# A change to a kernel

A Trainium2 kernel in raw Bass. Each change is traced through the code before it is run; then its result is given, and at the end why.

## The inputs

From the reference program:

~~~python
D_MODEL = 1024
BATCH = 1
SEQ = 512
DEPTH = 2
DEC_BATCH = 1
DEC_SEQ = 32
PAST_LEN = 256
CHUNK = 64
Q_BLOCK = 128
N_MEM = 256
MEM_HEADS = 4
MEM_HEAD = D_MODEL // MEM_HEADS
MEM_SCALE = MEM_HEAD ** -0.5
RG_WIDTH = D_MODEL // 4
RG_BLOCKS = 4
RG_BLOCK = RG_WIDTH // RG_BLOCKS
CONV_W = 4
LRU_C = 8.0
RW_HEADS = 4
RW_HEAD = 64
RW_WIDTH = RW_HEADS * RW_HEAD
RW_DECAY_LORA = 32
RW_A_LORA = 32
RW_G_LORA = 64
RW_IN = 3 * RW_WIDTH + RW_DECAY_LORA + RW_A_LORA + RW_G_LORA
RW_SPLITS = [RW_WIDTH, 2 * RW_WIDTH, 3 * RW_WIDTH, 3 * RW_WIDTH + RW_DECAY_LORA,
             3 * RW_WIDTH + RW_DECAY_LORA + RW_A_LORA]
GN_EPS = 64e-5
L2_EPS = 1e-12
MLA_HEADS = 8
QK_NOPE = 64
QK_ROPE = 32
V_HEAD = 64
Q_LORA = 256
KV_LORA = 128
MLA_IN = Q_LORA + KV_LORA + QK_ROPE
MLA_WIDTH = MLA_HEADS * V_HEAD
MLA_SCALE = (QK_NOPE + QK_ROPE) ** -0.5
ROPE_BASE = 10000.0
MIX_IN = 2 * RG_WIDTH + RW_IN + MLA_IN
MIX_SPLITS = [RG_WIDTH, 2 * RG_WIDTH, 2 * RG_WIDTH + RW_IN]
EPS = 1e-6
~~~

The reference program's inputs, by name, type and shape:

~~~text
x_prompt: float32 [1, 512, 1024]
x_sample: float32 [1, 32, 1024]
state_rg_conv: float32 [2, 1, 3, 256]
state_rg_h: float32 [2, 1, 256]
state_rw_shift: float32 [2, 1, 896]
state_rw_wkv: float32 [2, 1, 4, 64, 64]
cache_mla_ckv: float32 [2, 1, 256, 128]
cache_mla_krope: float32 [2, 1, 256, 32]
cache_mem_k: float32 [2, 1, 256, 4, 256]
cache_mem_v: float32 [2, 1, 256, 4, 256]
mem_prompt: float32 [1, 256, 1024]
norm_mix: float32 [2, 1024]
w_in: float32 [2, 1024, 1824]
rg_conv_w: float32 [2, 4, 256]
rg_conv_b: float32 [2, 256]
rg_wa: float32 [2, 4, 64, 64]
rg_ba: float32 [2, 256]
rg_wx: float32 [2, 4, 64, 64]
rg_bx: float32 [2, 256]
rg_lambda: float32 [2, 256]
rw_mu: float32 [2, 896]
rw_w0: float32 [2, 256]
rw_w2: float32 [2, 32, 256]
rw_a0: float32 [2, 256]
rw_a2: float32 [2, 32, 256]
rw_g2: float32 [2, 64, 256]
rw_k_k: float32 [2, 256]
rw_k_a: float32 [2, 256]
rw_r_k: float32 [2, 4, 64]
rw_gn_w: float32 [2, 256]
rw_gn_b: float32 [2, 256]
mla_q_norm: float32 [2, 256]
mla_kv_norm: float32 [2, 128]
mla_w_uq: float32 [2, 256, 8, 96]
mla_w_uk: float32 [2, 128, 8, 64]
mla_w_uv: float32 [2, 128, 8, 64]
w_out: float32 [2, 1024, 1024]
norm_mem: float32 [2, 1024]
norm_mem_kv: float32 [2, 1024]
mem_w_q: float32 [2, 1024, 4, 256]
mem_w_k: float32 [2, 1024, 4, 256]
mem_w_v: float32 [2, 1024, 4, 256]
mem_w_o: float32 [2, 4, 256, 1024]
norm_ffn: float32 [2, 1024]
ffn_w1: float32 [2, 1024, 4096]
ffn_w2: float32 [2, 4096, 1024]
norm_final: float32 [1024]
~~~

## The kernel

This version passes the check below. Parts that the changes do not touch are left out, as marked.

~~~python
import numpy as np
import concourse.bass as bass
from concourse import mybir
from contextlib import ExitStack
DEPTH, SEQ, DEC, PAST, D = 2, 512, 32, 256, 1024
T = SEQ + DEC
HALF = T // 2
KT = D // 128
MEM, MHEADS = 256, 4
RG_COLS, CONV = 2, 4
RGW = (CONV - 1) + SEQ + (CONV - 1) + DEC
XCW = RGW - (CONV - 1)
# ... lines 13 to 15 left out
CH = 64
# ... lines 17 to 20 left out
HEADS, NOPE, ROPE = 8, 64, 32
# ... lines 22 to 24 left out
KEYS = T + PAST
# ... lines 26 to 50 left out
for _name, _w in (("ident", 128), ("ones", 128), ("bones", 128), ("mask2", 256), ("lev", 7 * CH),
                  ("id64", CH), ("cos", T), ("sin", T), ("reset", FR), ("maskk", SEQ), ("g_final", 8)):
# ... lines 53 to 55 left out
IN = ["x6", "g0", "g1", "x2", "x3", "x0", "x1", "gate0", "gate1", "cq0", "cq1", "ckv", "x4", "x5", "kr"]
# ... lines 57 to 72 left out
    eng = EVAC_ENGINE[STREAM[tile][0]]
    return eng, layer * EVAC_PER_LAYER[eng] + sum(
        EVAC_ENGINE[t[0]] == eng and t in EVACUATED for t in STREAM[:tile + 1])
OUTS = [("y_out", (128, 8, T)), ("last_out", (DEPTH, 128, 30)), ("wkv_out", (DEPTH, 128, 2, 2, 64)),
# ... lines 77 to 84 stand in the diff
        USES.append(("p", 5 * (_h + 1) + _b))
MUNITS = [(h, b) for h in range(MHEADS) for b in range(5)]
MEM_STEPS = [("", 0)] * 18
for _u, (_h, _b) in enumerate(MUNITS):
    MEM_STEPS += [("score", _u), ("turn", _u - 1) if _u else ("", 0),
                  ("weigh", 4 * (_h - 1) + _b) if _h and _b < 4 else ("", 0)] + [("", 0)] * (_b == 4)
MEM_STEPS += [("turn", len(MUNITS) - 1)] + [("weigh", 4 * MHEADS - 4 + _i) for _i in range(4)]
DIVIDES = {_i + 2: _n for _i, (_kind, _n) in enumerate(MEM_STEPS) if _kind == "score"}
def chunks_of(g):
    return (0, 1) if g < NG - 1 else (0,)
LANES = [list(range(0, NG - 1, 2)), [NG - 1] + list(range(1, NG - 1, 2))]
def lane_of(g):
    return int(g in LANES[1])
def _rec_steps():
    lanes = []
    for groups in LANES:
        lane = []
        for g in groups:
            lane += [("tokens", g, 0), ("score_l", g, 0), ("score_m", g, 0), ("merge", g, 0)]
            for b in range(1, LEVELS):
                lane += [("cross", g, b), ("merge", g, b)]
            lane += [("solve", g, 0), ("blocks", g, 0)] + [("state", g, c) for c in chunks_of(g)]
        lanes.append(lane)
    alone = len(lanes[1]) - len(lanes[0]) - 3
    lanes[1], first = lanes[1][alone:], lanes[1][:alone]
    slots = [("factor", 0, i) for i in range(FACTOR_STEPS)] + first
    for pair in zip(*lanes):
        slots += pair
    return slots + lanes[1][-3:], FACTOR_STEPS + alone
# ... lines 114 to 120 stand in the diff
    for i in range(len(REC_STEPS)):
        order += "r"
        if i < FACTOR_STEPS:
            order += ("", "aaa", "aaa", "a", "a")[i]
# ... lines 125 to 130 left out
    return order + "a" * (ATT_STEPS - order.count("a"))
TURNS = _turns()
PER_LAYER = {
# ... lines 134 to 139 left out
    "decay_cum": 1, "decay_exp": 1, "factors": 1,
    "tok_T": NG, "tok_out": NG, "score_l": NG, "score_l_out": NG, "score_m": NG, "score_m_out": NG,
    "cross": (LEVELS - 1) * NG, "cross_out": (LEVELS - 1) * NG, "merge": LEVELS * NG, "merge_out": LEVELS * NG,
    "mv": NG, "mv_out": NG, "solve": NG, "solve_out": NG, "blocks": NG, "blocks_out": NG,
# ... lines 144 to 151 stand in the diff
}
def build(nc, wall, lw_d, vec_d, cst_d, x_d, mem_d, mks_d, mvs_d, outs):
    F32, F32R = mybir.dt.float32, mybir.dt.float32r
    ALU = mybir.AluOpType
# ... lines 156 to 158 left out
    with ctx:
# ... lines 160 to 166 left out
        def carve(at, limit, **shapes):
            got = []
            for name, shape in shapes.items():
                col[name] = at
                got.append(place(name, at, (128,) + shape, F32)[(slice(None),) * (len(shape) + 1)])
# ... lines 172 to 176 left out
        xT, hT, ring, lw, vec, derv, cst, rs, stat, last_rows, mrs = carve(
# ... lines 178 to 185 left out
        xs, kk, cq, ckv, kr, rg, gate, raw, ell, bneg, aq, ak, aP, aPT = carve(
# ... lines 187 to 204 left out
        LG, MG, XX, P, TK, BK = ([a, b] for a, b in zip(ctx0, ctx1))
# ... lines 206 to 217 left out
        def C(name, a, b, rows=slice(0, 128)):
            return cst[rows, CST[name] + a:CST[name] + b]
        def V(l, name, i=0):
            return vec[:, l, VEC[name] + i:VEC[name] + i + 1]
        def W(name, a, b, rows=slice(0, 128)):
            return lw[rows, LW[name] + a:LW[name] + b]
        def bc(ap, n):
            return ap.unsqueeze(1).to_broadcast([ap.shape[0], n, ap.shape[-1]])
        def plain(ap):
            return ap.bitcast(F32)
        def pair(ap, n=2):
            return ap.rearrange("p (a b) -> p a b", a=n)
        ident, ones, bones = (C(n, 0, 128) for n in ("ident", "ones", "bones"))
        rows_of = [slice(0, 64), slice(64, 128)]
# ... lines 232 to 237 left out
        def bank(i, a=0, b=512):
            return PS[:, i * 512 + a:i * 512 + b]
# ... lines 240 to 253 left out
        before = dict(sq_ready=8, sq_added=7, rms_sum=1, rms_rstd=1)
        def at(l, name, i=1):
            return before.get(name, 0) + l * PER_LAYER[name] + i
        def tile_no(l, st, i=0):
            return l * NT + TILE[(st, i)]
        def wait_tile(e, l, st, i):
            e.wait_ge(pe_done, tile_no(l, st, i) + 1)
        def wait_evac(e, l, st, i):
# ... lines 262 to 290 stand in the diff
            mine = [step for step in REC_STEPS if step[0] == kind]
# ... lines 292 to 297 stand in the diff
            left = list(programs)
            while left:
                left = [p for p in left if next(p, "end") != "end"]
        def values_bank(l, i):
# ... lines 302 to 306 left out
        def _(e):
# ... lines 308 to 320 left out
            for k in range(8):
                e.wait_ge(y_ready, k + 1)
                e.dma_start(outs["y_out"][:, k, :], hT[:, k, :]).then_inc(stored["y"], 16)
            e.wait_ge(stored["y"], 16 * 8)
        @block.gpsimd
        def _(e):
# ... lines 327 to 336 left out
            for l in range(DEPTH):
# ... lines 338 to 345 left out
                e.tensor_copy(pair(last_rows[:, 26:30]), rh[:, :, SEQ - 1:T:DEC]).then_inc(s["rows_kept"], 1)
                for c, a in ((0, SEQ), (3, RGW - 3)):
                    e.tensor_copy(pair(last_rows[:, 14:26])[:, :, c:c + 3], rg[:, :, a:a + 3])
                wait_evac(e, l, "in", IN.index("x5"))
# ... lines 350 to 359 left out
                e.wait_ge(s["state_out"], at(l, "state_out", nth("state", NG - 1)))
# ... lines 361 to 387 left out
        def _(e):
            def mm(out, a, b, start=True, stop=True):
                return e.matmul(out, lhsT=a, rhs=b, start=start, stop=stop)
# ... lines 391 to 401 left out
            def beside_in(l, i):
                if i == 0:
                    rms(3 * l)
                elif i in (2, 3):
# ... lines 406 to 412 left out
                    rows = slice(32 * m, 32 * m + 32)
# ... lines 414 to 444 left out
            def dense_steps(l, st, group=None, h_from=0):
                for i in range(*((0, {"in": N_IN}.get(st, 8)) if group is None else (8 * group, 8 * group + 8))):
# ... lines 447 to 482 left out
                    if (st, i) == ("out", 1) and l == 0:
                        e.wait_ge(msq_added, 7)
                        mm(bank(6, 0, MEM), ones, msq[:, 0, :]).then_inc(mem_sum, 1)
# ... lines 486 to 490 left out
            for l in range(DEPTH):
                dense(l, "in", h_from=0)
                def part(out, a, b, start=True):
                    return e.matmul(out, lhsT=a, rhs=b, start=start, stop=True, skip_group_check=True)
                def tokens(g):
                    x, n = lane_of(g), 64 * len(chunks_of(g))
                    cols = slice(GRP * g, GRP * g + n)
                    e.wait_ge(s["factors"], at(l, "factors"))
                    i = LANES[x].index(g)
                    if i:
                        p = LANES[x][i - 1]
                        e.wait_ge(s["y_out"], at(l, "y_out", nth("state", p, chunks_of(p)[-1])))
                    for t in range(2):
                        e.transpose(bank(2 * x, 128 * t, 128 * t + 128)[0:n, :], xs[:, 4 + t, cols], ident)
                        e.transpose(bank(2 * x, 256 + 128 * t, 384 + 128 * t)[0:n, :], afr[:, 0, t, cols], ident)
                        e.transpose(bank(2 * x + 1, 128 * t, 128 * t + 128)[0:n, :], be[:, t, cols], ident)
                        last = e.transpose(bank(2 * x + 1, 256 + 128 * t, 384 + 128 * t)[0:n, :], ke[:, t, cols],
                                           ident)
                    last.then_inc(s["tok_T"], 1)
                def quads(g):
                    return [(h, c) for h, c in ((0, 0), (1, 1), (0, 1), (1, 0)) if c in chunks_of(g)]
                def score_l(g):
                    x = lane_of(g)
                    e.wait_ge(s["tok_out"], at(l, "tok_out", nth("tokens", g)))
                    for t in range(2):
                        for h, c in quads(g):
                            f = frames(g, c)
                            part(bank(2 * x + h, 128 * t, 128 * t + 128)[rows_of[c], :], bf[rows_of[h], t, f],
                                 afr[rows_of[h], :, t, f])
# ... lines 520 to 526 stand in the diff
                    x = lane_of(g)
                    e.wait_ge(s["score_l_out"], at(l, "score_l_out", nth("score_l", g)))
                    for t in range(2):
                        for h, c in quads(g):
                            f = frames(g, c)
                            last = part(bank(2 * x + h, 128 * t, 128 * t + 128)[rows_of[c], :], kf[rows_of[h], t, f],
                                        afr[rows_of[h], :, t, f])
                    last.then_inc(s["score_m"], 1)
                def cross(g, b):
                    x = lane_of(g)
                    e.wait_ge(s["merge_out"], at(l, "merge_out", nth("merge", g, b - 1)))
# ... lines 538 to 564 stand in the diff
                            for h in range(2):
                                for c in chunks_of(g):
                                    r, v = rows_of[c], 2 * t + h
                                    last = part(bank(2 * x + 1, 256 + 64 * v, 320 + 64 * v)[r, :],
                                                MG[x][r, 2 * h + t, 0:64], TK[x][r, 0, 64 * v:64 * v + 64])
                        last.then_inc(s["mv"], 1)
                def solve(g):
                    x = lane_of(g)
                    e.wait_ge(s["merge_out"], at(l, "merge_out", nth("merge", g, LEVELS - 1)))
                    e.wait_ge(s["mv_out"], at(l, "mv_out", nth("solve", g)))
                    for t in range(2):
                        for h in range(2):
                            for c in chunks_of(g):
                                r, v = rows_of[c], 2 * t + h
                                last = part(bank(2 * x, 128 * v, 128 * v + 128)[r, :], XX[x][r, 1, 2 * h + t, :],
                                            TK[x][r, 1:3, 64 * v:64 * v + 64])
                    last.then_inc(s["solve"], 1)
                def blocks(g):
                    x = lane_of(g)
                    e.wait_ge(s["solve_out"], at(l, "solve_out", nth("solve", g)))
                    WY = TK[x][:, 1:3, :].rearrange("p a (b n) -> p (a b) n", b=2)
                    for t in range(2):
                        for i, (h, c) in enumerate(quads(g)):
                            r, v, w = rows_of[c], 2 * t + h, 2 * h + t
                            o = bank(2 * x + c)[rows_of[h], :]
                            tok = [m[r, 64 * v:64 * v + 64] for m in (TK[x][:, 0, :], BK[x][:, 0, :], BK[x][:, 1, :])]
                            V, B, Ke = tok
                            part(o[:, 128 + 64 * t:192 + 64 * t], Ke, V, t == 0)
                            part(o[:, 64 * t:64 * t + 64], WY[r, v, 0:64], B, False)
                            part(o[:, 256 + 64 * t:320 + 64 * t], WY[r, v, 0:64], LG[x][r, w, 64:128], False)
                            part(o[:, 384 + 64 * t:448 + 64 * t], V, MG[x][r, w, 64:128], False)
# ... lines 596 to 602 left out
                def state(g, c):
                    x, n = lane_of(g), 2 * g + c
                    e.wait_ge(s["blocks_out"], at(l, "blocks_out", nth("blocks", g)))
                    if 0 < n < NCH - 1:
                        e.wait_ge(s["state_out"], at(l, "state_out", nth("state", (n - 1) // 2, (n - 1) % 2)))
# ... lines 608 to 616 left out
                def recurrence():
                    for kind, g, b in REC_STEPS:
# ... lines 619 to 634 left out
                        yield
                    yield from group_norm()
                def group_norm():
# ... lines 638 to 640 left out
                    yield
# ... lines 642 to 644 left out
                    yield
                    e.wait_ge(s["gn_rstd"], at(l, "gn_rstd"))
                    for t in range(2):
                        last = halves(Q(t), W("low", 128 * t, 128 * t + 128, rows_of[1]), xs[64:128, 6, 0:T])
                    last.then_inc(s["g_out"], 1)
                    yield
                def project(n):
# ... lines 652 to 675 stand in the diff
                        nk = 128 * b + 128
                        mm(o[:, 0:nk], aq[0:MKD, h % 2, 128 * b:128 * b + 128],
                           ak[0:MKD, h % 2, 0:nk]).then_inc(s["a_score"], 1)
                    else:
                        mm(o[0:DEC, 0:KEYS - SEQ], aq[0:QKD, h % 2, SEQ:T],
                           ak[0:QKD, h % 2, SEQ:KEYS]).then_inc(s["a_score"], 1)
                def turn(u):
                    h, b = UNITS[u]
                    e.wait_ge(s["a_norm"], at(l, "a_norm", u + 1))
                    if u:
                        e.wait_ge(s["a_T_out"], at(l, "a_T_out", u))
                    if b < 4:
                        for j in range(b + 1):
                            last = e.transpose(bank(6, 128 * j, 128 * j + 128),
                                               aP[:, u % 2, 128 * j:128 * j + 128], ident)
                    else:
                        e.transpose(bank(6, 0, DEC)[0:DEC, :], aP[0:DEC, u % 2, 0:DEC], ident[0:DEC, 0:DEC])
                        for j in range(2):
                            last = e.transpose(bank(6, 128 * j + 128, 128 * j + 128 + DEC),
                                               aP[0:DEC, u % 2, DEC + 128 * j:DEC + 128 * j + 128],
                                               ident[0:DEC, 0:DEC])
                    last.then_inc(s["a_T"], 1)
                def weigh(u):
                    h, b = UNITS[u]
                    e.wait_ge(s["a_T_out"], at(l, "a_T_out", u + 1))
                    if u >= 1:
# ... lines 702 to 713 stand in the diff
                                      aPT[:, u % 2, 128 * j + 128:128 * j + 128 + DEC], False, j == 1)
# ... lines 715 to 721 stand in the diff
                        score(u)
                        if u:
                            turn(u - 1)
                        yield
                        if h + 1 < HEADS:
                            project(5 * (h + 1) + b)
                        if u >= 2:
                            weigh(u - 2)
                        yield
                    turn(len(UNITS) - 1)
                    weigh(len(UNITS) - 2)
                    yield
                    weigh(len(UNITS) - 1)
                e.wait_ge(s["ckv_n"], at(l, "ckv_n"))
                e.wait_ge(s["bonus"], at(l, "bonus", 2))
                for kind, n in USES[:9]:
                    if kind == "p":
                        project(n)
                        continue
                    src = ckv[:, 128 * n:128 * n + (128 if n < 4 else DEC)] if n < 5 else \
                        W("ckv", 128 * (n - 5), 128 * (n - 4))
                    wait_bank(e, l, ("v", n))
                    mm(bank(bank_of(("v", n)))[0:src.shape[-1], :], src, W("uv", 0, 512)).then_inc(s["v_mm"], 1)
# ... lines 745 to 750 left out
                def attention_mem():
                    for kind, n in MEM_STEPS:
                        if kind == "score":
# ... lines 754 to 761 left out
                            m = 128 if b < 4 else DEC
                            keys = mkp if b < 4 else mks
                            for j in range(2):
                                last = mm(bank(4 + u % 2, 0, MEM)[0:m, :], mq[:, 2 * h + j, 128 * b:128 * b + m],
# ... lines 766 to 796 left out
        def _(e):
            steps = 0
            def act(out, in_, f, **kw):
                return e.activation(out, in_, f, **kw)
# ... lines 801 to 805 left out
            def split(n):
# ... lines 807 to 809 left out
                act(wH[:, n % SPLIT], ring[:, n % RING], ACT.Copy).then_inc(w_hi, 1)
# ... lines 811 to 824 left out
            def scaled_hi(l, gain, k):
                act(hH[:, k, :], xT[:, k, :], ACT.Copy, scale=V(l, gain, k)).then_inc(s["h_hi"], 1)
            def mixed_hi(src, k):
                act(hH[:, k, :], src[:, k, :], ACT.Copy).then_inc(s["h_hi"], 1)
# ... lines 829 to 837 left out
            for l in range(DEPTH):
                for i in range(N_IN):
# ... lines 840 to 888 left out
                    elif i == 12:
                        wait_evac(e, l, "in", IN.index("ckv"))
                        act(lat_sq[:, 0:2, :], cq, ACT.Square)
                        act(lat_sq[:, 2, :], ckv, ACT.Square).then_inc(s["lat_sq"], 1)
# ... lines 893 to 897 left out
                def decays():
                    e.wait_ge(s["decay_cum"], at(l, "decay_cum"))
                    act(decay.rearrange("p n t -> p t n"),
                        Lc.rearrange("p t (n i) -> p t n i", i=CH)[:, :, :, CH - 1], ACT.Exp, scale=-1.0)
# ... lines 902 to 905 left out
                def tokens_out(g):
                    x, r = lane_of(g), live(g)
                    e.wait_ge(s["tok_T"], at(l, "tok_T", nth("tokens", g)))
                    act(TK[x][r, 0:2, :], pair(bank(2 * x))[r], ACT.Copy)
                    act(BK[x][r], pair(bank(2 * x + 1))[r], ACT.Copy).then_inc(s["tok_out"], 1)
# ... lines 911 to 920 stand in the diff
                    x, r = lane_of(g), live(g)
                    e.wait_ge(s["solve"], at(l, "solve", nth("solve", g)))
                    act(TK[x][r, 1:3, :], pair(bank(2 * x))[r], ACT.Copy).then_inc(s["solve_out"], 1)
                def recurrence():
                    for kind, g, b in REC_STEPS:
                        if kind == "factor" and b == 2:
# ... lines 927 to 933 left out
                        yield
                    yield from group_norm()
                def group_norm():
                    e.wait_ge(s["gn_mean"], at(l, "gn_mean"))
                    act(ell[:, :, 0:T], yrw[:, :, 0:T], ACT.Square).then_inc(s["gn_sq"], 1)
                    yield
# ... lines 940 to 944 left out
                    yield
                    yield
                    e.wait_ge(stored["wkv"], 32 * (l + 1))
                    split(tile_no(l, "out", 0))
                    split(tile_no(l, "out", 1))
                    yield
                def nope_out(n):
# ... lines 952 to 958 stand in the diff
                def keys_out(n):
# ... lines 960 to 967 stand in the diff
                    h, b = UNITS[u]
                    e.wait_ge(s["a_T"], at(l, "a_T", u + 1))
                    if b < 4:
                        last = act(aPT[:, u % 2, 0:128 * b + 128], bank(6, 0, 128 * b + 128), ACT.Copy)
                    else:
                        act(aPT[0:DEC, u % 2, 0:DEC], bank(6, 0, DEC)[0:DEC, :], ACT.Copy)
                        last = act(pair(aPT[:, u % 2, 128:384])[:, :, 0:DEC],
                                   pair(bank(6, 128, 384))[:, :, 0:DEC], ACT.Copy)
                    last.then_inc(s["a_T_out"], 1)
                def head_out(u):
                    h, b = UNITS[u]
# ... lines 979 to 988 stand in the diff
                        n, nk = (128, 128 * b + 128) if b < 4 else (DEC, KEYS - SEQ)
                        e.wait_ge(s["a_max"], at(l, "a_max", u + 1))
                        act(aP[0:n, u % 2, 0:nk], bank(bank_of(("s", u)), 0, nk)[0:n, :], ACT.Exp, scale=MLA_SCALE,
                            bias=stat[0:n, 18 + u % 2:19 + u % 2],
                            accum_out=stat[0:n, 20 + u % 2:21 + u % 2]).then_inc(s["a_exp"], 1)
                        if u:
# ... lines 995 to 1001 stand in the diff
                    turned_out(len(UNITS) - 1)
                    head_out(len(UNITS) - 2)
                    yield
                    head_out(len(UNITS) - 1)
                e.wait_ge(s["rows_kept"], at(l, "rows_kept", 2))
                for kind, j in USES[:9]:
                    if kind == "p":
                        keys_out(j)
                        continue
                    if j == 5:
                        e.wait_ge(s["rg_done"], at(l, "rg_done"))
                    n = DEC if j == 4 else 128
                    e.wait_ge(s["v_mm"], at(l, "v_mm", j + 1))
                    act(values(j)[0:n, :], bank(bank_of(("v", j)))[0:n, :], ACT.Copy).then_inc(s["v_out"], 1)
# ... lines 1016 to 1018 left out
                e.wait_ge(s["a_o"], at(l, "a_o", 40))
                for k in range(8):
                    mixed_hi(hT if k >= 2 else rgo, k)
                for i in range(8):
# ... lines 1023 to 1033 left out
                    if i == 5:
                        e.wait_ge(s["mem_scaled"], at(l, "mem_scaled"))
                        act(memH[:, :, :], mem32, ACT.Copy).then_inc(s["mem_hi"], 1)
                    wait_evac(e, l, "out", i)
                    square(3 * l + 1, i)
                for st in ("mk", "mv"):
                    for i in range(8):
# ... lines 1041 to 1050 left out
                        if st == "mk":
                            act(mkp[:, i, :], bank(2 * (tile_no(l, st, i) % 2), 0, 256),
                                ACT.Copy).then_inc(evac["act"], 1)
                        else:
                            o = values_bank(l, i) * 512
                            act(mvp[:, :, 128 * i - 128:128 * i + 128], pair(PS[:, o:o + 1024])[:, :, 0:256],
                                ACT.Copy).then_inc(evac["act"], 1)
# ... lines 1058 to 1063 left out
                def attention_mem():
                    for kind, n in MEM_STEPS:
# ... lines 1066 to 1071 left out
                        elif kind == "turn":
# ... lines 1073 to 1075 left out
                            act(mPT[:, h % 2, :, 128 * b:128 * b + m], pair(bank(6, 0, 256))[:, :, 0:m],
                                ACT.Copy).then_inc(s["m_T_out"], 1)
                        elif kind == "weigh":
                            a, b = ((0, SEQ), (SEQ, T))[n % 2]
                            e.wait_ge(s["m_pv"], at(l, "m_pv", n + 1))
                            act(oT[:, n // 2, a:b], bank(7, 0, b - a), ACT.Copy).then_inc(s["m_o"], 1)
# ... lines 1082 to 1115 left out
        def _(e):
# ... lines 1117 to 1171 left out
            for l in range(DEPTH):
# ... lines 1173 to 1178 left out
                for i, name in enumerate(IN):
# ... lines 1180 to 1184 left out
                    if name[0] == "x":
                        tt(raw[:, t, 1:1 + SEQ], ps[:, 0:SEQ], rs[:, 0:SEQ], ALU.mult)
                        tt(raw[:, t, 2 + SEQ:RWW], ps[:, SEQ:T], rs[:, SEQ:T], ALU.mult).then_inc(evac["dve"], 1)
# ... lines 1188 to 1203 left out
                    elif name == "ckv":
                        tt(ckv, ps, rs, ALU.mult).then_inc(evac["dve"], 1)
                    elif name == "kr":
                        tt(kr[rope, :], ps[rope, :], C("cos", 0, T, rope), ALU.mult)
                        tt(aq[rope, 0, :], ps[swap, :], C("sin", 0, T, swap), ALU.mult).then_inc(evac["dve"], 1)
# ... lines 1209 to 1213 left out
                    else:
                        tt(rg[:, t, 3:3 + SEQ], ps[:, 0:SEQ], rs[:, 0:SEQ], ALU.mult)
                        tt(rg[:, t, 6 + SEQ:RGW], ps[:, SEQ:T], rs[:, SEQ:T], ALU.mult).then_inc(evac["dve"], 1)
# ... lines 1217 to 1265 left out
                    elif i == 12:
# ... lines 1267 to 1271 left out
                        stt(ckv, ckv, V(l, "kv_norm"), lat_r[:, 1, :], ALU.mult, ALU.mult).then_inc(s["ckv_n"], 1)
# ... lines 1273 to 1281 left out
                def decay_sums(i):
                    if i == 0:
                        for t in range(2):
                            ins = e.tensor_tensor_scan(Lc[:, t, :], C("reset", 0, FR), ell[:, t, :], 0.0, ALU.mult,
# ... lines 1286 to 1289 left out
                    by_chunk = lambda m: m.rearrange("p t (n i) -> p (t n) i", i=CH)
                    end = by_chunk(Lc)[:, :, CH - 1:CH].to_broadcast([128, 2 * NCH, CH])
# ... lines 1292 to 1300 left out
                    tt(bf, bneg, bf, ALU.mult)
                    tt(afr[:, 1, :, :], xs[:, 0:2, :], afr[:, 1, :, :], ALU.mult).then_inc(s["factors"], 1)
                def score_l_out(g):
                    x, r = lane_of(g), live(g)
# ... lines 1305 to 1321 stand in the diff
                    e.wait_ge(s["solve"], at(l, "solve", nth("solve", g)))
                    n = len(chunks_of(g))
                    d = decay[:, 2 * g:2 * g + n, :].rearrange("p c t -> p (c t)")
                    link(tt(P[x][:, 0:2 * n, :], bc(C("id64", 0, CH), 2 * n),
                            d.unsqueeze(2).to_broadcast([128, 2 * n, CH]), ALU.mult))
                def blocks_out(g):
                    x, n = lane_of(g), len(chunks_of(g))
                    e.wait_ge(s["blocks"], at(l, "blocks", nth("blocks", g)))
                    AD, rp = halves_of(XX[x])
                    tt(XX[x][:, 0, 0:2 * n, :].rearrange("p (c t) n -> p c (t n)", t=2), two_banks(x, 0, 128)[:, 0:n, :],
                       P[x][:, 0:2 * n, :].rearrange("p (c t) n -> p c (t n)", t=2), ALU.add)
                    for c in chunks_of(g):
                        ins = tt(rp[:, c, :, :], pair(bank(2 * x + c, 256, 384)), afr[:, 1, :, frames(g, c)], ALU.add)
                    ins.then_inc(s["blocks_out"], 1)
                def states_out(g, c):
                    x, n = lane_of(g), 2 * g + c
                    e.wait_ge(s["state_mm"], at(l, "state_mm", nth("state", g, c)))
                    m = min(CH, T - CH * n)
                    e.tensor_copy(S[:, 2 if n == NCH - 1 else (n + 1) % 2, :, :], pair(bank(2 * x + c, 128, 256))).then_inc(s["state_out"], 1)
                    e.tensor_copy(yrw[:, :, CH * n:CH * n + m], pair(bank(2 * x + c, 384, 512))[:, :, 0:m])\
                        .then_inc(s["y_out"], 1)
                def recurrence():
                    for kind, g, b in REC_STEPS:
# ... lines 1345 to 1359 left out
                        yield
                    yield from group_norm()
                def group_norm():
# ... lines 1363 to 1366 left out
                    yield
                    yield
# ... lines 1369 to 1375 left out
                    for t in range(2):
                        ins = tt(hT[:, 2 + t, :], Q(t), yrw[:, t, 0:T], ALU.mult)
                    ins.then_inc(s["rw_y"], 1)
                    yield
                    split(tile_no(l, "out", 0))
                    split(tile_no(l, "out", 1))
                    yield
                def queries_out(n):
# ... lines 1384 to 1390 stand in the diff
                    tt(q[rope, :], ps[rope, :], C("cos", a, b, rope), ALU.mult)
                    tt(rs[rope, a:b], ps[swap, :], C("sin", a, b, swap), ALU.mult).then_inc(s["q_read"], 1)
                    e.wait_ge(s["q_read"], at(l, "q_read", i))
                    tt(q[rope, :], q[rope, :], rs[rope, a:b], ALU.add).then_inc(s["q_out"], 1)
# ... lines 1395 to 1405 left out
                def size(b):
                    return (128, 128 * b + 128) if b < 4 else (DEC, KEYS - SEQ)
                def attention():
                    for j in range(2):
                        e.tensor_copy(ak[rope, j, 0:T], kr[rope, :])
# ... lines 1411 to 1423 stand in the diff
                    yield
                weave(recurrence(), attention())
                for k in range(8):
                    mixed_lo(l, 8, hT if k >= 2 else rgo, k)
# ... lines 1428 to 1501 left out
            for k in range(8):
                stt(hT[:, k, :], xT[:, k, :], C("g_final", k, k + 1), rs, ALU.mult, ALU.mult).then_inc(y_ready, 1)
# ... lines 1504 to 1508 left out
def _constants(norm_final):
    f = np.float32
    c = np.zeros((128, NCST), f)
    def put(name, a, rows=slice(0, 128)):
# ... lines 1513 to 1515 left out
    same = row // CH == col // CH
# ... lines 1517 to 1540 left out
def kernel(**inputs):
# ... lines 1542 to 1546 left out
    def rows(m):
# ... lines 1548 to 1555 left out
    def put(name, at, m, r=slice(0, 128)):
# ... lines 1557 to 1615 left out
    last = o["last_out"]
# ... lines 1617 to 1623 left out
    ckv = o["ckv_out"].transpose(0, 2, 1)[:, None]
# ... lines 1625 to 1630 left out
~~~

## The check

Each version is built for the chip and then run in the instruction-level simulator with its race detector on. The run must end, and the outputs must be finite and agree with the reference within bounds. A version can fail by a data race, a semaphore race, a deadlock, NaN or inf, wrong values, a read of memory that it has not written, or a refusal by the build. The simulator fills memory that was never written with NaN and refuses most reads of bytes that still belong to an earlier tile.

## Change 1, to the kernel above

~~~diff
--- before.py
+++ after.py
@@ -77,8 +77,9 @@
         ("ckv_out", (DEPTH, 128, T)), ("kr_out", (DEPTH, ROPE, T)),
         ("memk_out", (DEPTH, 128, 8, MEM)), ("memv_out", (DEPTH, 128, 2, D))]
 UNITS = [(h, b) for h in range(HEADS) for b in range(5)]
-PIECES = [(0, 256), (256, 512), (512, T)]
-USES = [("v", j) for j in range(5)] + [("p", 3), ("p", 4), ("v", 5), ("v", 6), ("p", 0), ("p", 1), ("p", 2)]
+PIECES = [(0, T // 2), (T // 2, T), (0, T // 2), (T // 2, T), (T, KEYS)]
+USES = [("v", j) for j in range(5)] + [("p", p) for p in (2, 3, 4)] + [("v", 5), ("v", 6), ("p", 0), ("p", 1)]
+FIRST = len(USES)
 for _u, (_h, _b) in enumerate(UNITS):
     USES.append(("s", _u))
     if _h + 1 < HEADS:
@@ -114,7 +115,7 @@
 LEVELS = 6
 FACTOR_STEPS = 5
 REC_STEPS, ALONE = _rec_steps()
-ATT_STEPS = 3 + 2 * len(UNITS) + 1
+ATT_STEPS = 2 + 2 * len(UNITS) + 1
 NORM_STEPS = 4
 def _turns():
     order = ""
@@ -144,8 +145,8 @@
     "state_mm": NCH, "state_out": NCH, "y_out": NCH,
     "gn_sum": 4, "gn_mean": 1, "gn_sq": 1, "gn_rstd": 1, "g_out": 1, "rw_y": 1,
     "lat_sq": 1, "lat_sum": 1, "lat_rstd": 1, "cq_n": 1, "ckv_n": 1, "kr_ready": 1,
-    "v_mm": 7, "v_out": 7, "q_mm": 3 * HEADS, "q_read": 3 * HEADS, "nope_out": 3 * HEADS, "q_out": 3 * HEADS, "k_mm": 2 * HEADS,
-    "k_out": 2 * HEADS,
+    "v_mm": 7, "v_out": 7, "q_mm": 2 * HEADS, "q_read": 2 * HEADS, "nope_out": 2 * HEADS, "q_out": 2 * HEADS, "k_mm": 3 * HEADS,
+    "k_out": 3 * HEADS,
     "a_score": 40, "a_max": 40, "a_exp": 40, "a_norm": 40, "a_T": 40, "a_T_out": 40, "a_pv": 40, "a_o": 40,
     "m_score": 20, "m_max": 20, "m_exp": 20, "m_norm": 20, "m_T": 20, "m_T_out": 20, "m_pv": 16, "m_o": 16,
     "mem_scaled": 1, "mem_hi": 1, "memn": 1, "hid_sq": 32, "hid_hi": 32, "hid_lo": 32,
@@ -262,29 +263,34 @@
             eng, v = evac_value(l, TILE[(st, i)])
             e.wait_ge(evac[eng], v)
         def bank_of(use):
-            return 4 + USES.index(use) % 2
+            i = USES.index(use)
+            return 4 + (i % 2 if i < FIRST else use[0] == "p")
         def values(j):
             return av[:, (j + 2) % 7, :]
         def wait_bank(e, l, use):
-            i = USES.index(use)
-            if i < 2:
+            same = [u for u in USES[:USES.index(use)] if bank_of(u) == bank_of(use)]
+            if not same:
                 return
-            kind, n = USES[i - 2]
+            kind, n = same[-1]
             if kind == "v":
                 e.wait_ge(s["v_out"], at(l, "v_out", n + 1))
             elif kind == "s":
                 e.wait_ge(s["a_exp"], at(l, "a_exp", n + 1))
-            elif n % 5 < 3:
-                e.wait_ge(s["q_read"], at(l, "q_read", 3 * (n // 5) + n % 5 + 1))
-                e.wait_ge(s["nope_out"], at(l, "nope_out", 3 * (n // 5) + n % 5 + 1))
+            elif n % 5 < 2:
+                e.wait_ge(s["q_read"], at(l, "q_read", 2 * (n // 5) + n % 5 + 1))
+                e.wait_ge(s["nope_out"], at(l, "nope_out", 2 * (n // 5) + n % 5 + 1))
             else:
-                e.wait_ge(s["k_out"], at(l, "k_out", 2 * (n // 5) + n % 5 - 2))
+                e.wait_ge(s["k_out"], at(l, "k_out", 3 * (n // 5) + n % 5 - 1))
         def weave(recurrence, attention):
             for turn in TURNS:
                 next(recurrence if turn == "r" else attention, None)
             for program in (recurrence, attention):
                 for _ in program:
                     pass
+        def weighed(n):
+            return bank(5, 384, 384 + n)
+        def crossed(x, a=0, b=256):
+            return bank(7, 256 * x + a, 256 * x + b)
         def two_banks(x, a, b, rows=slice(0, 128)):
             return PS[rows, 1024 * x:1024 * x + 1024].rearrange("p (h n) -> p h n", h=2)[:, :, a:b]
         def nth(kind, g, b=0):
@@ -292,6 +298,8 @@
             return mine.index((kind, g, b)) + 1
         def live(g):
             return slice(0, 64 * len(chunks_of(g)))
+        def far(g):
+            return slice(0, 128) if len(chunks_of(g)) == 2 else rows_of[1]
         def frames(g, c):
             return slice(GRP * g + CH * c, GRP * g + CH * c + CH)
         def in_turn(*programs):
@@ -520,7 +528,7 @@
                     for t in range(2):
                         for h, c in quads(g):
                             f = frames(g, c)
-                            last = part(bank(2 * x + h, 256 + 64 * t, 320 + 64 * t)[rows_of[c], :],
+                            last = part(bank(2 * x + h, 256 + 64 * t, 320 + 64 * t)[rows_of[1 - c], :],
                                         afr[rows_of[h], 0, t, f], bf[rows_of[h], t, f])
                     last.then_inc(s["score_l"], 1)
                 def score_m(g):
@@ -538,27 +546,31 @@
                     for w in range(4):
                         for c in chunks_of(g):
                             r = rows_of[c]
-                            last = part(bank(2 * x + 1, 64 * w, 64 * w + 64)[r, :], LG[x][r, w, 0:64],
+                            last = part(crossed(x, 64 * w, 64 * w + 64)[rows_of[1 - c], :], LG[x][r, w, 0:64],
                                         XX[x][r, 0, w, :])
                     last.then_inc(s["cross"], 1)
                 def merge(g, b):
                     x = lane_of(g)
                     if b == 0:
                         e.wait_ge(s["score_m_out"], at(l, "score_m_out", nth("score_m", g)))
+                        for c in range(2):
+                            q = rows_of[1 - c]
+                            unit = ident[q, CH * (1 - c):CH * (1 - c) + CH], bc(C("id64", 0, CH, q), 4)
+                            part(pair(bank(2 * x, 0, 256), 4)[rows_of[c]], *unit)
+                            part(pair(bank(2 * x + 1, 0, 256), 4)[q], *unit)
                         for c in chunks_of(g):
-                            r = rows_of[c]
-                            unit = ident[r, CH * c:CH * c + CH]
-                            part(pair(bank(2 * x), 8)[r], unit, bc(C("id64", 0, CH, r), 8))
-                            part(bank(2 * x, 0, 256)[r, :], unit, P[x][r].rearrange("p a b -> p (a b)"), False)
+                            q = rows_of[1 - c]
+                            part(bank(2 * x, 0, 256)[rows_of[c], :], ident[q, CH * (1 - c):CH * (1 - c) + CH],
+                                 P[x][q].rearrange("p a b -> p (a b)"), False)
                     else:
                         e.wait_ge(s["cross_out"], at(l, "cross_out", nth("cross", g, b)))
                     for w in range(4):
                         for c in chunks_of(g):
-                            r = rows_of[c]
+                            r, q = rows_of[c], rows_of[1 - c]
                             if 0 < b < LEVELS - 1:
-                                part(bank(2 * x, 64 * w, 64 * w + 64)[r, :], XX[x][r, 1, w, :], P[x][r, w, :], False)
-                            last = part(bank(2 * x, 256 + 64 * w, 320 + 64 * w)[r, :], P[x][r, w, :],
-                                        XX[x][r, 1, w, :] if b else C("id64", 0, CH, r), False)
+                                part(bank(2 * x, 64 * w, 64 * w + 64)[r, :], XX[x][q, 1, w, :], P[x][q, w, :], False)
+                            last = part(bank(2 * x + 1, 64 * w, 64 * w + 64)[q, :], P[x][q, w, :],
+                                        XX[x][q, 1, w, :] if b else C("id64", 0, CH, q), False)
                     last.then_inc(s["merge"], 1)
                     if b == LEVELS - 1:
                         for t in range(2):
@@ -652,24 +664,21 @@
                     h, p = n // 5, n % 5
                     wait_bank(e, l, ("p", n))
                     o = bank(bank_of(("p", n)))
-                    if p < 3:
-                        a, b = PIECES[p]
+                    a, b = PIECES[p]
+                    if p < 2:
                         for k in range(2):
                             last = mm(o[:, 0:b - a], W("uq", (k * HEADS + h) * 128, (k * HEADS + h + 1) * 128),
                                       cq[:, k, a:b], k == 0, k == 1)
                         last.then_inc(s["q_mm"], 1)
-                    elif p == 3:
-                        mm(o[0:64, :], W("uk", 64 * h, 64 * h + 64), ckv[:, 0:SEQ]).then_inc(s["k_mm"], 1)
                     else:
-                        mm(o[0:64, 0:DEC], W("uk", 64 * h, 64 * h + 64), ckv[:, SEQ:T])
-                        mm(o[0:64, DEC:DEC + PAST], W("uk", 64 * h, 64 * h + 64),
-                           W("ckv", 0, PAST)).then_inc(s["k_mm"], 1)
+                        mm(o[0:64, 0:b - a], W("uk", 64 * h, 64 * h + 64),
+                           ckv[:, a:b] if p < 4 else W("ckv", 0, PAST)).then_inc(s["k_mm"], 1)
                 def score(u):
                     h, b = UNITS[u]
                     if b == 0:
-                        e.wait_ge(s["q_out"], at(l, "q_out", 3 * h + 3))
-                        e.wait_ge(s["nope_out"], at(l, "nope_out", 3 * h + 3))
-                        e.wait_ge(s["k_out"], at(l, "k_out", 2 * h + 2))
+                        e.wait_ge(s["q_out"], at(l, "q_out", 2 * h + 2))
+                        e.wait_ge(s["nope_out"], at(l, "nope_out", 2 * h + 2))
+                        e.wait_ge(s["k_out"], at(l, "k_out", 3 * h + 3))
                     wait_bank(e, l, ("s", u))
                     o = bank(bank_of(("s", u)))
                     if b < 4:
@@ -702,12 +711,12 @@
                         e.wait_ge(s["a_o"], at(l, "a_o", u))
                     rows = rows_of[h % 2]
                     if b < 4:
-                        o = bank(7, 0, 128)[rows, :]
+                        o = weighed(128)[rows, :]
                         for j in range(b + 1):
                             last = mm(o, values(j)[:, 64 * h:64 * h + 64], aPT[:, u % 2, 128 * j:128 * j + 128],
                                       j == 0, j == b)
                     else:
-                        o = bank(7, 0, DEC)[rows, :]
+                        o = weighed(DEC)[rows, :]
                         mm(o, values(4)[0:DEC, 64 * h:64 * h + 64], aPT[0:DEC, u % 2, 0:DEC], True, False)
                         for j in range(2):
                             last = mm(o, values(5 + j)[:, 64 * h:64 * h + 64],
@@ -715,7 +724,7 @@
                     last.then_inc(s["a_pv"], 1)
                 def attention():
                     e.wait_ge(s["cq_n"], at(l, "cq_n"))
-                    for p in range(3):
+                    for p in range(2):
                         project(p)
                         yield
                     for u, (h, b) in enumerate(UNITS):
@@ -911,10 +920,14 @@
                 def merged_out(g, b):
                     x, r = lane_of(g), live(g)
                     e.wait_ge(s["merge"], at(l, "merge", nth("merge", g, b)))
-                    i = b == LEVELS - 1
-                    act(XX[x][r, i:2, :, :].rearrange("p a b n -> p (a b) n"),
-                        pair(bank(2 * x, 256 * i, 512), 8 - 4 * i)[r], ACT.Copy).then_inc(s["merge_out"], 1)
-                    if i:
+                    if b < LEVELS - 1:
+                        act(XX[x].rearrange("p a b n -> p a (b n)"), two_banks(x, 0, 256), ACT.Copy)\
+                            .then_inc(s["merge_out"], 1)
+                    else:
+                        for c in chunks_of(g):
+                            last = act(XX[x][rows_of[c], 1, :, :], pair(bank(2 * x + 1, 0, 256), 4)[rows_of[1 - c]],
+                                       ACT.Copy)
+                        last.then_inc(s["merge_out"], 1)
                         e.wait_ge(s["mv"], at(l, "mv", nth("solve", g)))
                         act(TK[x][r, 2, :], bank(2 * x + 1, 256, 512)[r, :], ACT.Copy).then_inc(s["mv_out"], 1)
                 def solved_out(g):
@@ -952,7 +965,7 @@
                     h, p = n // 5, n % 5
                     if h >= 2:
                         e.wait_ge(s["a_score"], at(l, "a_score", 5 * (h - 1)))
-                    e.wait_ge(s["q_mm"], at(l, "q_mm", 3 * h + p + 1))
+                    e.wait_ge(s["q_mm"], at(l, "q_mm", 2 * h + p + 1))
                     a, b = PIECES[p]
                     act(aq[0:64, h % 2, a:b], bank(bank_of(("p", n)), 0, b - a)[0:64, :],
                         ACT.Copy).then_inc(s["nope_out"], 1)
@@ -960,8 +973,8 @@
                     h = n // 5
                     if h >= 2:
                         e.wait_ge(s["a_score"], at(l, "a_score", 5 * (h - 1)))
-                    e.wait_ge(s["k_mm"], at(l, "k_mm", 2 * h + n % 5 - 2))
-                    a, b = (0, SEQ) if n % 5 == 3 else (SEQ, KEYS)
+                    e.wait_ge(s["k_mm"], at(l, "k_mm", 3 * h + n % 5 - 1))
+                    a, b = PIECES[n % 5]
                     act(ak[0:64, h % 2, a:b], bank(bank_of(("p", n)), 0, b - a)[0:64, :],
                         ACT.Copy).then_inc(s["k_out"], 1)
                 def turned_out(u):
@@ -979,10 +992,10 @@
                     n = 128 if b < 4 else DEC
                     e.wait_ge(s["a_pv"], at(l, "a_pv", u + 1))
                     rows = rows_of[h % 2]
-                    act(hT[rows, 4 + h // 2, 128 * b:128 * b + n], bank(7, 0, n)[rows, :],
+                    act(hT[rows, 4 + h // 2, 128 * b:128 * b + n], weighed(n)[rows, :],
                         ACT.Copy).then_inc(s["a_o"], 1)
                 def attention():
-                    for p in range(3):
+                    for p in range(2):
                         nope_out(p)
                         yield
                     for u, (h, b) in enumerate(UNITS):
@@ -995,7 +1008,7 @@
                             turned_out(u - 1)
                         yield
                         if h + 1 < HEADS:
-                            (nope_out if b < 3 else keys_out)(5 * (h + 1) + b)
+                            (nope_out if b < 2 else keys_out)(5 * (h + 1) + b)
                         if u >= 2:
                             head_out(u - 2)
                         yield
@@ -1305,17 +1318,18 @@
                     e.wait_ge(s["score_l"], at(l, "score_l", nth("score_l", g)))
                     tt(pair(LG[x].rearrange("p a n -> p (a n)"))[r], two_banks(x, 0, 256, r),
                        bc(C("mask2", 0, 256, r), 2)[:, :, :], ALU.mult)
-                    tt(pair(P[x].rearrange("p a n -> p (a n)"))[r], two_banks(x, 256, 384, r),
-                       bc(C("lev", 0, 128, r), 2), ALU.mult).then_inc(s["score_l_out"], 1)
+                    q = far(g)
+                    tt(pair(P[x].rearrange("p a n -> p (a n)"))[q], two_banks(x, 256, 384, q),
+                       bc(C("lev", 0, 128, q), 2), ALU.mult).then_inc(s["score_l_out"], 1)
                 def score_m_out(g):
                     x, r = lane_of(g), live(g)
                     e.wait_ge(s["score_m"], at(l, "score_m", nth("score_m", g)))
                     tt(pair(MG[x].rearrange("p a n -> p (a n)"))[r], two_banks(x, 0, 256, r),
                        bc(C("mask2", 0, 256, r), 2), ALU.mult).then_inc(s["score_m_out"], 1)
                 def cross_out(g, b):
-                    x, r = lane_of(g), live(g)
+                    x, r = lane_of(g), far(g)
                     e.wait_ge(s["cross"], at(l, "cross", nth("cross", g, b)))
-                    tt(P[x][r], pair(bank(2 * x + 1, 0, 256), 4)[r], bc(C("lev", CH * b + CH, CH * b + 2 * CH, r), 4),
+                    tt(P[x][r], pair(crossed(x), 4)[r], bc(C("lev", CH * b + CH, CH * b + 2 * CH, r), 4),
                        ALU.mult).then_inc(s["cross_out"], 1)
                 def diagonals(g):
                     x = lane_of(g)
@@ -1384,7 +1398,7 @@
                     h, p = n // 5, n % 5
                     if h >= 2:
                         e.wait_ge(s["a_score"], at(l, "a_score", 5 * (h - 1)))
-                    i = 3 * h + p + 1
+                    i = 2 * h + p + 1
                     e.wait_ge(s["q_mm"], at(l, "q_mm", i))
                     a, b = PIECES[p]
                     q, ps = aq[:, h % 2, a:b], bank(bank_of(("p", n)), 0, b - a)
@@ -1411,13 +1425,13 @@
                         e.tensor_copy(ak[rope, j, T:KEYS], W("kr", 0, PAST, rope))
                         e.tensor_copy(aq[chunk_rows, j, :], C("cos", 0, T, chunk_rows))
                         e.tensor_copy(ak[chunk_rows, j, 0:SEQ], C("maskk", 0, SEQ, chunk_rows))
-                    for p in range(3):
+                    for p in range(2):
                         queries_out(p)
                         yield
                     for u, (h, b) in enumerate(UNITS):
                         maximum(u, "a", *size(b), MLA_SCALE, bank_of(("s", u)))
                         yield
-                        if h + 1 < HEADS and b < 3:
+                        if h + 1 < HEADS and b < 2:
                             queries_out(5 * (h + 1) + b)
                         normalise(u, "a", aP, *size(b))
                         yield
~~~

### Trace

1. Hunks in order.
 - `PIECES` becomes five column ranges (0–272, 272–544, the same two again for keys, 544–800). `USES` gets a new prefix and `FIRST = len(USES)`.
 - `ATT_STEPS` drops by one. `PER_LAYER` has q counts of 2·HEADS and k counts of 3·HEADS.
 - `bank_of` and `wait_bank` are rewritten for banks 4 and 5. New helpers are `weighed` (bank 5, columns 384 up), `crossed` (bank 7) and `far`.
 - `score_l`, `cross` and `merge` place P and X on the opposite 64 rows. X moves to bank 2x+1.
 - `project`, `score` and `attention` on TensorE use the new counts; `weigh` writes to `weighed`.
 - ScalarE: `merged_out`, `nope_out`, `keys_out`, `head_out`, `attention`.
 - VectorE: `score_l_out`, `cross_out`, `queries_out`, `attention`.

2. Counts of the pieces. Head h has p = 0, 1 for queries and p = 2, 3, 4 for keys. Query index: `2 * h + p + 1`, which is 1, 2 for h=0 and 15, 16 for h=7; `PER_LAYER` gives 16. Key index: `3 * h + n % 5 - 1`, so p=2 gives 1, p=4 gives 3, and h=7, p=4 gives 24; `PER_LAYER` gives 24. `score` at b=0 waits for 2h+2 and 3h+3. In later heads b < 2 calls `nope_out` and `queries_out`, and b = 2, 3, 4 calls `keys_out`. These agree.

3. Steps of attention. There are two project yields, two per unit, then one after the last turn, so 2 + 80 + 1 = 83. This equals the new `ATT_STEPS`. Widths are 272, 272 and 256 columns, each at most 512, and `W("ckv", 0, PAST)` matches width 256. This closes.

4. Rows of the recurrence for c=0, with r = 0–63 and q = 64–127. `score_l` puts P raw on q, and `score_l_out` masks rows `far(g)`. `cross` reads LG and XX[0] on r and writes bank 7 on q; `cross_out` writes P on q. `merge` reads XX[1] and P on q, adding P's product to bank 2x on r and X's to bank 2x+1 on q. The last `merged_out` brings rows q back to r, where `solve` reads XX[1]. The algebra holds.

5. Does the one-chunk group leave holes? `merged_out` at b < 5 reads all 128 rows of both banks. `merge` at b=0 loops `for c in range(2)` for the units, so bank 2x rows 0–63 and 64–127 and bank 2x+1 likewise are written. P on rows 0–63 is not read by `merge` in that group: the loops use `chunks_of(g)` with q = 64–127; `diagonals` writes those rows before `blocks_out` reads them. No hole is left.

6. Row tiles within a bank. In bank 7, output rows q always come from row tile r, for both lanes. In bank 2x+1, the last merges write rows q from row tile q, and `mv` writes rows r from row tile r, so each quadrant is fed by one row tile. No TensorE against TensorE conflict arises there.

7. The prefix of `USES`, written out:
 - Index 0–4: ("v",0) to ("v",4).
 - Index 5–7: ("p",2), ("p",3), ("p",4).
 - Index 8: ("v",5). Index 9: ("v",6).
 - Index 10: ("p",0). Index 11: ("p",1). `FIRST` = 12.
 The old prefix had v0–v4, p3, p4, v5, v6 in its first nine places. The new one needs ten places for the same job.

8. Who walks this prefix? TensorE has `for kind, n in USES[:9]:` and ScalarE has `for kind, j in USES[:9]:`. No hunk touches either line. Both now take indices 0–8 and stop after ("v",5). The matmul for ("v",6) is not issued by this loop and its copy into `values(6)` is not made. In layer 0 `v_mm` gets 6 increments and `v_out` gets 6.

9. Does another printed line supply ("v",6)? The remaining uses are `project`, `score` and the unit loop, none of which increments `v_mm` or `v_out`. Lines 745–750 and 1016–1018 are left out and untouched. The old nine-entry loop already made all seven values, matching `"v_mm": 7`, so the printed lines leave no seventh.

10. Who waits for the seventh? `attention` on TensorE calls `project(0)`, then `project(1)`.
 - `wait_bank(("p",0))`: index 10, bank 4. The last earlier use of bank 4 is index 8, ("v",5), so the wait is `v_out >= 6` in layer 0. Six increments meet it.
 - `wait_bank(("p",1))`: index 11, bank 5. The last earlier use of bank 5 is index 9, ("v",6), so the wait is `at(0, "v_out", 7)` = 7. `v_out` stands at 6.
 Could a later increment rescue it? The next `v_out` increments are those of layer 1 on ScalarE. That engine's attention reaches `nope_out(1)`, which waits for `q_mm >= 2`. That increment sits behind the blocked wait on TensorE. TensorE waits on `v_out`, ScalarE on `q_mm`, and VectorE in `queries_out(1)` on the same `q_mm`. The cycle is closed.

11. When is it met? `TURNS` appends `("", "aaa", "aaa", "a", "a")` after the first five "r" turns. After the second "r" come three attention turns, the second of which is `project(1)`. That lies in the factor steps, before any `merge` or `weigh`.

12. Banks, briefly. `weigh(u - 2)` writes bank 5 columns 384 up straight after `project`, while `nope_out` and `queries_out` may read columns 0–272 of that bank. The last `merged_out` reads bank 2x+1 columns 0–256 while `mv` writes columns 256–512, and no wait lies between. The Trainium skill's PSUM page states that two engines on one bank and quadrant collide even at disjoint columns. These are real suspicions, but they come in turns that follow step 10's wait.

13. Weighing. The blocked wait holds on every schedule, in layer 0, at the second query piece. The possible PSUM bank conflicts lie later and are not reached. The same missing value would leave `values(6)` unwritten for decode, also later. The forecast is that the run stops with TensorE waiting for `v_out` to reach 7 while it stays at 6.

Verdict before the run: it deadlocks (chance of passing: 3 in 100).

### Result

The version deadlocked.

~~~text
DeadlockException: Deadlock detected!
simulate(): machine quiescent with 37 timeline(s) still parked — deadlock:
  core 0 I-16343: parked on SemWait { wait: SyncWait { sync_type: semaphore, id: 199, ant_name: Some("q_mm"), wait_mode: sem_ge_imm, wait_value: Some(2), wait_reg: None }, receive_overhead_ns: 8 }
  core 0 I-1688: parked on SemWait { wait: SyncWait { sync_type: semaphore, id: 198, ant_name: Some("v_out"), wait_mode: sem_ge_imm, wait_value: Some(7), wait_reg: None }, receive_overhead_ns: 29 }
[cut]
~~~

## Trying a fix

Steps 7 to 10 found this fault: `USES[:9]` ends before ("v", 6), so `v_out` stops at 6 under the wait for 7, and `q_mm` never reaches 2. Both walks, on TensorE and on ScalarE, must include the tenth entry.

~~~diff
--- before.py
+++ after.py
@@ -744,5 +744,5 @@
                 e.wait_ge(s["ckv_n"], at(l, "ckv_n"))
                 e.wait_ge(s["bonus"], at(l, "bonus", 2))
-                for kind, n in USES[:9]:
+                for kind, n in USES[:FIRST - 2]:
                     if kind == "p":
                         project(n)
@@ -1018,5 +1018,5 @@
                     head_out(len(UNITS) - 1)
                 e.wait_ge(s["rows_kept"], at(l, "rows_kept", 2))
-                for kind, j in USES[:9]:
+                for kind, j in USES[:FIRST - 2]:
                     if kind == "p":
                         keys_out(j)
~~~

`FIRST - 2` is 10, so both engines handle ("v", 6), and `v_mm` and `v_out` reach 7 per layer, as `PER_LAYER` says. The two query pieces stay with `attention`. The risk is what the deadlock hid: `weigh` shares bank 5 with the projections, and `mv` writes bank 2x+1 while the last `merged_out` may read it. Their columns are disjoint, so a check by bytes accepts them; a check by bank might not. Chance of passing: 82 in 100.

The patched version failed with a data race.

~~~text
PsumBankConflict: PSUM bank conflict (core 0): Activation READ(PS) and the earlier PE WRITE(PS) both use PSUM bank 5, partitions 0-31, and nothing orders them: the earlier instruction is PE instruction #778 and engine Activation is only synchronized with PE instructions through #777. Two engines may not access one 2048-byte PSUM bank within the same 32-partition quadrant at the same time, reads included and whether or not their bytes overlap (here partitions 0-63 on PE and 0-63 on Activation): the bank is one single-ported RAM per partition and the hardware does not arbitrate. On trn2 the NEFF runs to completion and NRT reports TRAINIUM_NC_ERROR_TYPE_PSUM_COLLISION (NRT_EXEC_COMPLETED_WITH_ERR, code 1004), a colliding read can return corrupted data and a colliding Activation or DVE write is mostly dropped; measured for every pairing of a PE write, an Activation read or write and a DVE read or write in one block, clean across quadrants and across banks. Order the two with a semaphore wait, or put them on different banks. (neuron-cc's scheduler fences such pairs, in a pass concourse do
~~~

### A second try, on top of the first

The first fault is gone; the bank conflict it hid now shows, which step 12 suspected. PE instruction #778 writes bank 5, the Activation read is ordered only through #777, and both use partitions 0-63. Likely #778 belongs to the first `weigh`, issued straight after `project(7)`, while `keys_out(7)` reads the piece. The change set this off by placing `weighed` in bank 5. The reverse pair is open too: `project` may write while the last `head_out` reads. Waits must order both pairs. The same slip stands twice more: `mv` writes bank 2x+1 beside the last `merged_out`, and in bank 7 one lane's `cross` may follow the other lane's before its `cross_out` has read. Waits at these places keep the new layout. The message ends cut.

~~~diff
--- before.py
+++ after.py
@@ -272,5 +272,7 @@
             if not same:
                 return
-            kind, n = same[-1]
+            wait_read(e, l, same[-1])
+        def wait_read(e, l, use):
+            kind, n = use
             if kind == "v":
                 e.wait_ge(s["v_out"], at(l, "v_out", n + 1))
@@ -544,4 +546,6 @@
                     x = lane_of(g)
                     e.wait_ge(s["merge_out"], at(l, "merge_out", nth("merge", g, b - 1)))
+                    if nth("cross", g, b) > 1:
+                        e.wait_ge(s["cross_out"], at(l, "cross_out", nth("cross", g, b) - 1))
                     for w in range(4):
                         for c in chunks_of(g):
@@ -574,4 +578,5 @@
                     last.then_inc(s["merge"], 1)
                     if b == LEVELS - 1:
+                        e.wait_ge(s["merge_out"], at(l, "merge_out", nth("merge", g, b)))
                         for t in range(2):
                             for h in range(2):
@@ -734,6 +739,10 @@
                         yield
                         if h + 1 < HEADS:
+                            if u >= 3:
+                                e.wait_ge(s["a_o"], at(l, "a_o", u - 2))
                             project(5 * (h + 1) + b)
                         if u >= 2:
+                            if h + 1 < HEADS:
+                                wait_read(e, l, ("p", 5 * (h + 1) + b))
                             weigh(u - 2)
                         yield
~~~

Each access to bank 5 by `project` or `weigh` now follows the reads before it, and `cross` and `mv` follow the reads of their banks. Every new wait is met by work of the same or an earlier turn: ScalarE reads the piece before `head_out` waits, and `merged_out` signals before it waits for `mv`. The counts in `PER_LAYER` stay. What remains is a conflict with left-out users of banks 5 and 7. Chance of passing: 80 in 100.

The patched version passed the check.

The run confirms the ten-entry walks together with the waits as a set; no run tested the `mv` or `cross` wait alone, and the patched version was not run on a chip. The patch cures both faults and keeps the new layout. It gives up the overlap of `weigh` with the reads of the piece before it, of `project` with the earlier `head_out`, of `mv` with the last `merged_out`, and of one lane's `cross` with the other lane's `cross_out`.

## Why change 1 failed

The rule for the deadlock is in the code: a wait needs an increment that can be reached. Before the change, nine entries covered two key pieces and all seven values. A chip would hang too (not run); the Trainium skill's page on debugging hangs names unsatisfiable semaphore waits as a cause.

The second fault has its own rule, from the Trainium skill's PSUM page: two engines that use one bank and quadrant need an order between them, even for disjoint columns and even when one or both of them only read. Separate banks protected these lines before. `weigh` had bank 7 and the pieces had banks 4 and 5. The last `merged_out` read bank 2x while `mv` wrote bank 2x+1. Each lane's `cross` wrote its own bank 2x+1, so the other lane's `cross_out` never read it.

The trace in hindsight. The forecast was right, and by the real cause. Steps 7, 8 and 10 decided it, and they hold: ten entries needed, nine walked, `v_out` at 6 against a wait for 7. Step 9 leaned a little on left-out lines; the parked wait for 7 settles that nothing there supplies the seventh increment in layer 0.

Step 12 suspected two second faults. The run of the first try bore out the one in bank 5, with `keys_out`, which the step did not name, as the likely reader; no run showed the one about `mv`, which the patched version orders all the same. The trace missed a third place: `crossed` puts both lanes in bank 7, and the printed `cross` waits only for its own lane's `merge_out`, so one lane's matmuls may write that bank while `cross_out` reads the other lane's columns. Step 12 also missed the reverse pair in bank 5, `project` against the earlier `head_out`.

To carry over. When a change lengthens a schedule list such as `USES`, check every literal slice of it, also in lines outside the diff, on both the producing and the draining engine. Then count the increments against the highest value waited for. When a change moves a result to another PSUM bank, list every engine's accesses to that bank and check that each pair from two different engines in one quadrant is ordered.
